# A change to a kernel

A Trainium2 kernel in raw Bass. Each change is traced through the code before it is run; then its result is given, and at the end why.

## The inputs

From the reference program:

~~~python
D_MODEL = 1024
BATCH = 1
SEQ = 512
DEPTH = 2
HEAD_DIM = 64
BLK = 128
NEG = -1e30
RMS_EPS = 1e-6
FOX_HEADS = 8
DIL_HEADS = 8
DIL_BRANCHES = ((128, 1), (512, 4), (2048, 16))
MLA_HEADS = 8
MLA_Q_RANK = 384
MLA_KV_RANK = 256
MLA_NOPE = 64
MLA_ROPE = 32
MLA_V = 64
ROPE_THETA = 10000.0
SWA_Q_HEADS = 8
SWA_KV_HEADS = 2
SWA_WINDOW = 128
N_GROUPS = 4
EXPERTS_PER_GROUP = 8
N_EXPERTS = N_GROUPS * EXPERTS_PER_GROUP
EXPERT_TOPK = 2
D_EXPERT = 256
EVEN_SPLIT = [FOX_HEADS * HEAD_DIM] * 3 + [FOX_HEADS] + [DIL_HEADS * HEAD_DIM] * 3
EVEN_IN = sum(EVEN_SPLIT)
EVEN_MIX = (FOX_HEADS + DIL_HEADS) * HEAD_DIM
ODD_SPLIT = [MLA_Q_RANK, MLA_KV_RANK, MLA_ROPE, SWA_Q_HEADS * HEAD_DIM, SWA_KV_HEADS * HEAD_DIM, SWA_KV_HEADS * HEAD_DIM]
ODD_IN = sum(ODD_SPLIT)
ODD_MIX = MLA_HEADS * MLA_V + SWA_Q_HEADS * HEAD_DIM
N_EVEN = (DEPTH + 1) // 2
N_ODD = DEPTH // 2
kernel_name = "hybrid_fox_dilated_mla_swa_hmoe"
F32 = jnp.float32
_drawn_inputs = setup_inputs
def setup_inputs(seed: int = 0) -> dict:
    key = jax.random.key(seed)
    ks = jax.random.split(key, 24)
    def nrm(k, shape, scale):
        return scale * jax.random.normal(k, shape, F32)
    def gain(k, shape):
        return 1.0 + 0.01 * jax.random.normal(k, shape, F32)
    return {
        "x": nrm(ks[0], (BATCH, SEQ, D_MODEL), 1.0),
        "attn_norm": gain(ks[1], (DEPTH, D_MODEL)),
        "ffn_norm": gain(ks[2], (DEPTH, D_MODEL)),
        "final_norm": gain(ks[3], (D_MODEL,)),
        "e_w_in": nrm(ks[4], (N_EVEN, D_MODEL, EVEN_IN), D_MODEL ** -0.5),
        "e_b_f": jax.random.uniform(ks[5], (N_EVEN, FOX_HEADS), F32, 1.0, 4.0),
        "e_w_out": nrm(ks[6], (N_EVEN, EVEN_MIX, D_MODEL), EVEN_MIX ** -0.5),
        "o_w_in": nrm(ks[7], (N_ODD, D_MODEL, ODD_IN), D_MODEL ** -0.5),
        "o_q_norm": gain(ks[8], (N_ODD, MLA_Q_RANK)),
        "o_kv_norm": gain(ks[9], (N_ODD, MLA_KV_RANK)),
        "o_w_uq": nrm(ks[10], (N_ODD, MLA_Q_RANK, MLA_HEADS * (MLA_NOPE + MLA_ROPE)), MLA_Q_RANK ** -0.5),
        "o_w_ukv": nrm(ks[11], (N_ODD, MLA_KV_RANK, MLA_HEADS * (MLA_NOPE + MLA_V)), MLA_KV_RANK ** -0.5),
        "o_sinks": nrm(ks[12], (N_ODD, SWA_Q_HEADS), 1.0),
        "o_w_out": nrm(ks[13], (N_ODD, ODD_MIX, D_MODEL), ODD_MIX ** -0.5),
        "moe_w_group": nrm(ks[14], (DEPTH, D_MODEL, N_GROUPS), D_MODEL ** -0.5),
        "moe_b_group": nrm(ks[15], (DEPTH, N_GROUPS), 0.01),
        "moe_w_router": nrm(ks[16], (DEPTH, D_MODEL, N_EXPERTS), D_MODEL ** -0.5),
        "moe_b_router": nrm(ks[17], (DEPTH, N_EXPERTS), 0.01),
        "moe_w_gate": nrm(ks[18], (DEPTH, N_GROUPS, EXPERTS_PER_GROUP, D_MODEL, D_EXPERT), D_MODEL ** -0.5),
        "moe_w_up": nrm(ks[19], (DEPTH, N_GROUPS, EXPERTS_PER_GROUP, D_MODEL, D_EXPERT), D_MODEL ** -0.5),
        "moe_w_down": nrm(ks[20], (DEPTH, N_GROUPS, EXPERTS_PER_GROUP, D_EXPERT, D_MODEL), D_EXPERT ** -0.5),
    }
def setup_inputs(seed=0):
    import zlib
    import numpy as np
    out = dict(_drawn_inputs(seed))
    spreads = {}
    factors = {'final_norm': 36.074,
     'o_q_norm': 5.558,
     'o_kv_norm': 4.512,
     'moe_b_group': 3.225,
     'o_sinks': 8.0}
    for name, (base, spread) in spreads.items():
        noise = np.random.default_rng([zlib.crc32(name.encode()), seed]).standard_normal(out[name].shape)
        drawn = base * np.exp(spread * noise) if base else spread * noise
        out[name] = __import__('jax').numpy.asarray(drawn.astype(out[name].dtype))
    for name, factor in factors.items():
        out[name] = (out[name] * factor).astype(out[name].dtype)
    return out
~~~

## The kernel

This version passes the check below. Parts that the changes do not touch are left out, as marked.

~~~python
import concourse.bass as bass
from concourse import mybir
from contextlib import ExitStack
import numpy as np
DM, S, C = 1024, 512, 4
KD = DM // 128
H, HD = 8, 64
NE, DE, SLOTS = 32, 256, 64
QR, KVR, NOPE, ROPE = 384, 256, 64, 32
OOB = 1 << 20
BIG = 1e30
MAXOV = (2 * S - 1) // SLOTS
C_ID, C_TRI, C_ONE, C_IOTA, C_TOK, C_OOB, C_THR, C_EPS, C_RANK = 0, 128, 256, 384, 416, 432, 433, 440, 441
C_SLOT = C_RANK + 128
# ... lines 15 to 17 left out
def shape_constants():
# ... lines 19 to 31 left out
    for k in range(2):
        t[:, C_TOK + 4 * k:C_TOK + 4 * k + 4] = 2 * tok
        t[:, C_TOK + 8 + 4 * k:C_TOK + 12 + 4 * k] = 2 * (2 * tok + k)
        for q in range(2):
            at = C_SLOT + 8 * q + 4 * k
# ... lines 37 to 61 left out
    return {"const_table": t, "const_aug": aug.reshape(4, H * S), "const_qrot": qrot,
            "const_krot": krot.reshape(128, 128)}
def trunk(nc, x, attn_norm, ffn_norm, final_norm, e_w_in, e_b_f, e_w_out, o_w_in, o_q_norm, o_kv_norm,
          o_w_uq, o_w_ukv, o_sinks, o_w_out, moe_w_group, moe_b_group, moe_w_router, moe_b_router,
          moe_w_gate, moe_w_up, moe_w_down, const_table, const_aug, const_qrot, const_krot, out):
    f32, i32 = mybir.dt.float32, mybir.dt.int32
    ALU, ACT = mybir.AluOpType, mybir.ActivationFunctionType
    X = mybir.AxisListType.X
# ... lines 70 to 75 stand in the diff
    wd_v = [moe_w_down[l].rearrange("g e (p c) d -> (g e) p (c d)", p=128) for l in range(2)]
# ... lines 77 to 81 left out
    FOX0, ZF0, DIL0 = 0, 3 * fw, 3 * fw + H
# ... lines 83 to 88 stand in the diff
    def slot_of(e):
# ... lines 90 to 92 left out
    OCCUPANTS = {b: [] for b in ("W0", "W1", "W2", "W3", "Q", "K", "oT", "D0", "D1", "D2", "D3", "D4", "T0", "T1", "VP", "W0b")}
    for n in range(6):
        OCCUPANTS[f"W{n % 4}"].append(("even", n))
    for lay in range(2):
# ... lines 97 to 107 left out
    FIRST_KEY = {f: [0] * 4 for f in (DIL, FOX, MLA)}
    FIRST_KEY[SWA] = [0, 0, 1, 2]
    MASK = {DIL: (C_DIL, 512), FOX: (C_CAUSAL, 512), MLA: (C_CAUSAL, 512), SWA: (C_SWA, 256)}
# ... lines 111 to 117 left out
    with ctx:
        def sb(name, shape, dt=f32):
            return ctx.enter_context(nc.sbuf_tensor(name, shape, dt))
        def sem(name):
            return ctx.enter_context(nc.semaphore(name))
        h = sb("h", [128, C, DM])
        hnT = sb("hnT", [128, KD, S])
        Q = sb("Q", [128, H, S])
        K = sb("K", [128, H, S])
        oT = sb("oT", [128, KD, S])
        V = sb("V", [128, C, 512])
        W = [sb(f"W{i}", [128, 4096]) for i in range(4)]
# ... lines 130 to 132 left out
        small = sb("small", [128, 520])
# ... lines 134 to 146 left out
        bank = [ctx.enter_context(nc.psum_tensor(f"bank{i}", [128, 512], f32)) for i in range(8)]
        ident = cst[:, C_ID:C_ID + 128]
        iota = cst[:, C_IOTA:C_IOTA + 32]
        hn_row = Q[:, :, :].rearrange("p h s -> p (h s)").rearrange("p (c d) -> p c d", c=C)
        flatQ = Q[:, :, :].rearrange("p h s -> p (h s)")
        flatK = K[:, :, :].rearrange("p h s -> p (h s)")
        flatV = V[:, :, :].rearrange("p c s -> p (c s)")
        flatO = oT[:, :, :].rearrange("p k s -> p (k s)")
        flatT = hnT[:, :, :].rearrange("p k s -> p (k s)")
        BUF = {"W0": W[0][:, :], "W1": W[1][:, :], "W2": W[2][:, :], "W3": W[3][:, :], "Q": flatQ, "K": flatK,
# ... lines 157 to 169 left out
        Xg = [flatK[:, 512 * i:512 * i + 512] for i in range(4)]
# ... lines 171 to 174 left out
        Y = [flatK[:, 3072:3584], flatK[:, 3584:4096]]
# ... lines 176 to 178 left out
        gidx, sidx = small[:, 388:420].bitcast(i32), small[:, 420:452].bitcast(i32)
# ... lines 180 to 182 left out
        orec, oidx = small[:, 508:512].bitcast(i32), small[:, 512:514].bitcast(i32)
# ... lines 184 to 186 left out
        junk = flatV[:, 0:1024]
        PTs = [PT[:, :], D[2][:, 640:1920]]
        pt_bank = [3, 4, 6, 7]
        cq_row = flatK[:, 1024:3712].rearrange("p (c n) -> p c n", c=C)
# ... lines 191 to 193 left out
        qkv_gain = P[:, 1, 0:QR + KVR]
# ... lines 195 to 201 stand in the diff
        rank_hot32 = flatK[:, 3072:4096].rearrange("p (n r) -> p n r", n=2 * C)
        facts = PT[:, 0:256].bitcast(f16).rearrange("p (n q e) -> p n q e", n=2 * C, q=2)
        wfacts = PT[:, 256:768].rearrange("p (n q e) -> p n q e", n=2 * C, q=2)
        def r(at, *dims):
            n = int(np.prod(dims))
            v = flatP[:, at:at + n]
# ... lines 208 to 234 left out
        s_yhalf = sem("second_choices_loaded")
# ... lines 236 to 240 left out
        s_nt = sem("norm_transposed")
        s_ntA = sem("norm_t_out_act")
        s_ntV = sem("norm_t_out_dve")
# ... lines 244 to 285 left out
        s_wf = sem("slot_weights_spread")
# ... lines 287 to 293 stand in the diff
        s_gu = sem("gate_up_done")
# ... lines 295 to 298 left out
        s_y = sem("down_done")
        s_ye = sem("down_out")
# ... lines 301 to 308 stand in the diff
        s_av = sem("act_order")
# ... lines 310 to 319 left out
        def _(sp):
# ... lines 321 to 324 left out
            def load_cols(buf, dst, src, c0, width):
                sp.dma_start(dst, src[:, :, c0:c0 + width]).then_inc(s_ld[buf], 48)
            def w_tile(n):
                return W[n][:, :].rearrange("p (k n) -> p k n", k=KD)
            def load_expert(lay, w, gate_up, down, done, down_done):
                for v, part, count in ((wg_v[lay], 0, 16), (wu_v[lay], 1, 32)):
                    dst = gate_up[part].rearrange("p (h x) -> p h x", h=2)
                    sp.dma_start(dst, v[bass.ds(w, 1), :, :, :].rearrange("a p h x -> (a p) h x"))\
                      .then_inc(done, count)
                sp.dma_start(down, wd_v[lay][bass.ds(w, 1), :, :].rearrange("a p x -> (a p) x"))\
                  .then_inc(down_done, 16)
            def load_half(lay, e, part):
                gate_up, _, done, _ = expert_slot(lay, e)
                sp.dma_start(gate_up[part].rearrange("p (h x) -> p h x", h=2), (wg_v, wu_v)[part][lay][e])\
                  .then_inc(done[0], 16 if slot_of(e) == 6 or not part else 32)
# ... lines 340 to 342 left out
            def load_down(lay, e):
                _, down, _, done = expert_slot(lay, e)
                sp.dma_start(down, wd_v[lay][e]).then_inc(done[0], 16)
# ... lines 346 to 351 stand in the diff
                sp.wait_ge(s_og, 8 * lay + 4)
                load_gate_up(lay, 4)
                rows = h_dram[lay].rearrange("(s h) d -> s (h d)", h=2)
                for c in range(C):
                    sp.wait_ge(s_oga, 8 * lay + 5 + c)
                    sp.dma_start(rows[128 * c:128 * c + 128, :], h[:, c, :]).then_inc(s_hst, 16)
# ... lines 358 to 366 left out
            def experts(lay):
                base = NE * lay
                for e in range(NSLOT, NE):
                    sp.wait_ge(s_gu, base + slot_before(e) + 1)
                    load_gate_up(lay, e)
                    if e > NSLOT:
                        sp.wait_ge(s_y, base + slot_before(e - 1) + 1)
                        load_down(lay, e - 1)
                sp.wait_ge(s_y, base + slot_before(NE - 1) + 1)
                load_down(lay, NE - 1)
            def further_tiles(lay):
# ... lines 378 to 380 left out
                with sp.If(n_over > 0):
                    sp.wait_ge(s_y, NE * (lay + 1))
                    with sp.Fori(0, n_over) as o:
# ... lines 384 to 386 left out
                        load_expert(lay, ex, GATE_UP["W0"], D[0][:, :], o_["loaded"], o_["down"])
                        tv = tab_dram[lay].rearrange("(r e) w -> r (e w)", e=NE)
                        for half in range(2):
                            sp.dma_start(orec[64 * half:64 * half + 64, :],
# ... lines 391 to 411 stand in the diff
            load_cols("W0", w_tile(0), ewin_v, EVEN_COLS[4], 512)
            for e in (0, 1, 6):
                load_down(0, e)
            sp.wait_ge(s_pj, 8)
            load_cols("W1", w_tile(1), ewin_v, EVEN_COLS[5], 512)
            sp.wait_ge(s_pj, 12)
# ... lines 418 to 423 stand in the diff
            load_gate_up(0, 2)
            sp.wait_ge(s_pj, 24)
            load_gate_up(0, 3)
            load_down(0, 4)
# ... lines 428 to 439 stand in the diff
                sp.dma_start(odd_tile[4][:, k, :, 0:96],
                             o_w_uq[0, 128 * k:128 * k + 128, :].rearrange("p (h n) -> p h n", h=H))\
# ... lines 442 to 449 stand in the diff
            load_gate_up(1, 1)
# ... lines 451 to 454 left out
            load_down(1, 4)
# ... lines 456 to 463 stand in the diff
            sp.wait_ge(s_out, 16 * C)
        @block.gpsimd
        def _(pool):
            order = [0]
            last_half_row = pool.to_reg(2 * S - 1)
            last_result = pool.to_reg(4 * S - 1)
            def then(ins):
                order[0] += 1
                ins.then_inc(s_pl, 1)
                pool.wait_ge(s_pl, order[0])
            def hold(at=1):
                return nc.gpsimd.tensor_tensor(turn[:, at:at + 1], turn[:, 0:1], turn[:, 0:1], ALU.add)
            def load_gain(v):
                src = final_norm.rearrange("(a n) -> a n", a=1) if v else attn_norm[0:1, :]
                pool.dma_start(gain, src.partition_broadcast(128).rearrange("a b n -> a (b n)")).then_inc(s_gain, 16)
# ... lines 479 to 483 left out
            def alibi_rows(kv_heads):
                pool.dma_start(Q[64:66, :, :].rearrange("p h s -> p (h s)"), const_aug[0:2, :]).then_inc(s_aug, 16)
                pool.dma_start(K[64:66, 0:kv_heads, :].rearrange("p h s -> p (h s)"),
                               const_aug[2:4, 0:kv_heads * S]).then_inc(s_aug, 16)
            def routing(lay):
# ... lines 489 to 491 left out
                pool.dma_start(rbias[:, 0:4], moe_b_group[lay:lay + 1, :].partition_broadcast(128)
                               .rearrange("a b n -> a (b n)")).then_inc(s_small, 16)
                pool.dma_start(rbias[:, 4:36], moe_b_router[lay:lay + 1, :].partition_broadcast(128)
# ... lines 495 to 498 left out
            def gather(lay, dst, idx_col, done):
# ... lines 500 to 507 stand in the diff
            def expert_rows(lay):
                base = NE * lay
                pool.wait_ge(s_idx, lay + 1)
# ... lines 511 to 526 stand in the diff
                            pool.dma_start(gain_t, attn_norm[1].rearrange("(k p) -> p k", p=128),
                                           allow_slow_non_contiguous=True).then_inc(s_gain, 16)
                            pool.dma_start(qkv_gain[:, 0:QR], o_q_norm[0:1, :].partition_broadcast(128)
                                           .rearrange("a b n -> a (b n)")).then_inc(s_small, 16)
# ... lines 531 to 548 stand in the diff
                                                in_=rec[:, 4 * kc:4 * kc + 4], in_offset=None,
                                                bounds_check=S * NE - 1, oob_is_err=False).then_inc(o_["table"], 16)
                    pool.wait_ge(o_["table"], 32 * C)
                    hold(3).then_inc(o_["out"], 1)
                    with pool.Fori(0, n_over) as o:
                        pool.wait_ge(o_["indices"], o + 1)
                        hold()
# ... lines 556 to 566 stand in the diff
            for i in range(2):
# ... lines 568 to 570 left out
            pool.dma_start(Q[65:66, :, :].rearrange("p h s -> p (h s)"), const_aug[2:3, :]).then_inc(s_aug, 16)
            pool.dma_start(Q[64:65, :, :].rearrange("p h s -> p (h s)"), c_dram[1:2, :]).then_inc(s_aug, 16)
            pool.dma_start(K[65:66, :, :].rearrange("p h s -> p (h s)"), c_dram[0:1, :]).then_inc(s_aug, 16)
# ... lines 574 to 576 left out
            pool.wait_ge(s_yadd, C)
# ... lines 578 to 597 left out
        def _(pe):
# ... lines 599 to 609 left out
            def transpose_normed(c):
                pe.wait_ge(s_hn, c + 1)
                for half in range(2):
                    if c:
                        pe.wait_ge((s_ntA, s_ntV)[half], c)
                    for kk in range(4):
                        k = 4 * half + kk
                        last = nc.tensor.transpose(bank[3 + half][:, 128 * kk:128 * kk + 128],
                                                   hn_row[:, c, 128 * k:128 * k + 128], ident)
                    last.then_inc(s_nt, 1)
# ... lines 620 to 629 stand in the diff
                pe.wait_ge(s_ntA, 4 * (v // 2) + 4)
                pe.wait_ge(s_ntV, 4 * (v // 2) + 4)
# ... lines 632 to 641 left out
            def project_rows(w, ready, c0, width, per_group, chunks=range(C)):
                pe.wait_ge(*ready)
                for c in chunks:
                    if c % per_group == 0:
                        b = group_start()
                    at = (c % per_group) * width
# ... lines 648 to 666 left out
            def transposes(f, u):
                g = H * f + u
                pe.wait_ge(s_nrm, 4 * g + 4)
                for j in range(4):
                    if g:
                        pe.wait_ge((s_teA, s_teV)[j % 2], 2 * g - 1 + j // 2)
                    for a, i in enumerate(q_chunks(f, j)):
                        at = p_col(f, i) + 128 * (j - FIRST_KEY[f][i])
# ... lines 675 to 814 left out
            def gate_up(e2, w):
                for half in range(2):
                    for k in range(4):
                        xt = XT[e2][:, 128 * k + 64 * half:128 * k + 64 * half + 64]
                        at = 1024 * half + 256 * k
# ... lines 820 to 829 left out
            def down(e2, d):
# ... lines 831 to 836 left out
            def experts(lay):
# ... lines 838 to 840 left out
                def finish(e):
# ... lines 842 to 844 left out
                    if base + e >= 2:
                        pe.wait_ge(s_ye, base + e - 1)
                    down(e % 2, d).then_inc(s_y, 1)
                for e in range(NE):
# ... lines 849 to 851 left out
                    gate_up(e % 2, w).then_inc(s_gu, 1)
                    if e + 1 < NE:
                        pe.wait_ge(s_g[(e + 1) % 4], 16 * (8 * lay + (e + 1) // 4 + 1))
                        transpose_rows((e + 1) % 2, Xg[(e + 1) % 4]).then_inc(s_xt, 1)
# ... lines 856 to 862 left out
            def further_tiles(lay):
                o_ = ov[lay]
# ... lines 865 to 870 stand in the diff
                        pe.wait_ge(o_["loaded"], o * 48 + 48)
# ... lines 872 to 874 left out
                        hidden_transposes(0).then_inc(o_["ht"], 1)
# ... lines 876 to 881 stand in the diff
            project_features(*even_tile(0), 4)
            pe.wait_ge(s_small, 16)
            for k in range(KD):
                last = nc.tensor.matmul(bank[5][0:8, :], zf_w[:, k, :], hnT[:, k, :], start=(k == 0), stop=(k == KD - 1))
# ... lines 886 to 894 left out
            attention(FOX, 24)
# ... lines 896 to 902 stand in the diff
            transpose_scaled(0)
# ... lines 904 to 946 left out
            for c in range(C):
                b = group_start()
                for k in range(2):
                    last = nc.tensor.matmul(b[:, :].rearrange("p (h n) -> p h n", h=H),
                                            hnT[:, 3 + k, 128 * c:128 * c + 128], ukv[:, k, :, 64:128],
                                            start=(k == 0), stop=(k == 1))
                last.then_inc(s_pj, 1)
            attention(MLA, 52)
# ... lines 955 to 960 stand in the diff
            group = [0]
            def then(ins):
                order[0] += 1
                ins.then_inc(s_av, 1)
                act.wait_ge(s_av, order[0])
# ... lines 966 to 1007 left out
            def norm_out(c):
                act.wait_ge(s_nt, 2 * c + 1)
                nc.scalar.activation(hnT[:, 0:4, 128 * c:128 * c + 128],
                                     bank[3][:, :].rearrange("p (k t) -> p k t", k=4), ACT.Copy).then_inc(s_ntA, 1)
            def norm_out_scaled(c):
                if c == 0:
# ... lines 1014 to 1020 stand in the diff
                g = group[0]
# ... lines 1022 to 1156 left out
        def _(dve):
            order = [0]
            group = [0]
            def then(ins):
                order[0] += 1
                ins.then_inc(s_dv, 1)
                dve.wait_ge(s_dv, order[0])
# ... lines 1164 to 1166 left out
            def norm_chunk(v, c):
                root_inverse(v, c)
                if c == 0:
                    dve.wait_ge(s_gain, 16 * (v // 2 + 1))
                nc.vector.scalar_tensor_tensor(hn_row[:, c, :], h[:, c, :], rstd[:, c:c + 1], gain,
                                               ALU.mult, ALU.mult).then_inc(s_hn, 1)
            def norm_out(c):
                dve.wait_ge(s_nt, 2 * c + 2)
                nc.vector.tensor_copy(hnT[:, 4:8, 128 * c:128 * c + 128],
                                      bank[4][:, :].rearrange("p (k t) -> p k t", k=4)).then_inc(s_ntV, 1)
            def root_chunk(c):
                root_inverse(2, c)
                nc.vector.tensor_scalar(root_diag[c], ident, rstd[:, c:c + 1], None, ALU.mult).then_inc(s_hn, 1)
            def norm_out_scaled(c):
                if c == 0:
# ... lines 1182 to 1188 stand in the diff
                g = group[0]
# ... lines 1190 to 1192 left out
            def features_out(dst, scale, heads):
                for hh in range(1, heads, 2):
                    b = next_group()
                    nc.vector.tensor_scalar(dst[0:64, hh, :], b[64:128, :], scale, None, ALU.mult).then_inc(s_pjV, 1)
# ... lines 1197 to 1200 left out
            def masks(f, u):
# ... lines 1202 to 1204 left out
                at, width = MASK[f]
# ... lines 1206 to 1213 left out
            def normalise(f, u):
                g = H * f + u
                dve.wait_ge(s_exp, 4 * g + 4)
                sums = slice(4 * (g % 2), 4 * (g % 2) + 4)
# ... lines 1218 to 1247 left out
            def mixer_add(lay):
                def add(half, c):
                    g = 8 * lay + 4 * half + c
                    dve.wait_ge(s_og, g + 1)
                    part = h[:, c, 512 * half:512 * half + 512]
# ... lines 1253 to 1285 left out
                def place(c):
                    dve.wait_ge(s_rank, 4 * lay + c + 1)
                    for k in range(2):
                        ins = nc.vector.tensor_tensor_reduce(out=pick[k], in0=bank[7][:, 32 * c:32 * c + 32],
# ... lines 1290 to 1292 left out
                    for k in range(2):
                        ins = nc.vector.tensor_scalar(rank_hot[:, C * k + c, :], cst[:, C_RANK:C_RANK + 128],
                                                      rpos[k][:, c:c + 1], None, ALU.is_equal)
                    ins.then_inc(s_facts, 1)
# ... lines 1297 to 1313 left out
            def routing(lay):
                dve.wait_ge(s_slots, lay + 1)
                for q, idx in enumerate((gidx, sidx)):
# ... lines 1317 to 1322 stand in the diff
                  .then_inc(s_rsub, 1)
                dve.wait_ge(s_rexp, lay + 1)
                then(nc.vector.tensor_reduce(gsum, gexp, X, ALU.add))
                nc.vector.tensor_scalar(esum, ed, 1.0, None, ALU.add)
                then(nc.vector.reciprocal(gw, gsum))
                then(nc.vector.reciprocal(einv, esum))
                then(nc.vector.tensor_tensor(wgt[:, 0, :], einv, gw, ALU.mult))
                then(nc.vector.tensor_tensor(wgt[:, 1, :], wgt[:, 0, :], ed, ALU.mult))
                then(nc.vector.tensor_tensor(wroot, wgt, rstd[:, 0:C].unsqueeze(1).to_broadcast([128, 2, C]), ALU.mult))
# ... lines 1332 to 1335 left out
                for k in range(2):
                    then(nc.vector.tensor_tensor(epick, oh[k], iota.unsqueeze(1).to_broadcast([128, C, NE]), ALU.mult))
                    ins = nc.vector.tensor_reduce(epos[k], epick, X, ALU.add)
                    if k == 0:
                        then(ins)
                ins.then_inc(s_pfree, 1)
            def spread_ranks(lay):
                for k in range(2):
                    ins = nc.vector.tensor_tensor(rank_hot32[:, C * k:C * k + C, :],
# ... lines 1345 to 1347 left out
            def records(lay):
# ... lines 1349 to 1355 left out
                for k in range(2):
                    ins = nc.vector.scalar_tensor_tensor(rslot[k], rpos[k], float(NE), epos[k], ALU.mult, ALU.add)
# ... lines 1358 to 1385 left out
            def indices(gather_idx, scatter_idx, records, done):
                half = cst[:, C_OOB:C_OOB + 1]
                nc.vector.tensor_scalar(gather_idx, records[:, :, 0], half, -float(OOB), ALU.add, ALU.add)
                nc.vector.tensor_scalar(scatter_idx, records[:, :, 1], half, -float(OOB), ALU.add, ALU.add)\
                  .then_inc(done, 1)
            def hidden(e2, weight, done):
                nc.vector.scalar_tensor_tensor(hid[e2][64:128, :], bank[2 + e2][64:128, 0:256], weight,
                                               sil[e2][64:128, :], ALU.mult, ALU.mult).then_inc(done, 1)
            def rows_in(e2, done):
                nc.vector.tensor_tensor(XT[e2].rearrange("p (k h t) -> p k h t", k=4, h=2),
                                        bank[e2][:, :].rearrange("p (k h t) -> p k h t", k=4, h=2),
                                        rows_gain.rearrange("p h k -> p k h").unsqueeze(3).to_broadcast([128, 4, 2, 64]),
                                        ALU.mult).then_inc(done, 1)
            def experts(lay):
                base = NE * lay
                dve.wait_ge(s_xt, base + 1)
                rows_in(0, s_xte)
                spread_ranks(lay)
# ... lines 1404 to 1410 stand in the diff
                        dve.wait_ge(s_xt, base + 2)
# ... lines 1412 to 1417 left out
                    if 0 < e < NE - 1:
                        dve.wait_ge(s_xt, base + e + 2)
# ... lines 1420 to 1422 left out
                    if e == 1:
# ... lines 1424 to 1435 stand in the diff
                        dve.wait_ge(o_["xt"], o + 1)
                        rows_in(0, o_["xte"])
# ... lines 1438 to 1473 stand in the diff
                if c:
# ... lines 1475 to 1478 left out
            nc.vector.tensor_scalar(sinks[:, H:2 * H], sinks[:, 0:H], -1.0, None, ALU.mult)
            dve.wait_ge(s_zf, 1)
            nc.vector.tensor_scalar(zf[0], bank[5][0:8, :], bf_sb[:, 0:1], None, ALU.add).then_inc(s_zfv, 1)
            dve.wait_ge(s_zfv, 1)
            nc.vector.scalar_tensor_tensor(zf[1], zf[0], -1.0, zf[0], ALU.mult, ALU.min).then_inc(s_zfv, 1)
            dve.wait_ge(s_zfa, 1)
            nc.vector.scalar_tensor_tensor(zf[0], zf[0], 0.0, zf[1], ALU.min, ALU.subtract).then_inc(s_zfv, 1)
            dve.wait_ge(s_zfv, 3)
            then(nc.vector.memset(zf[1], 0.0))
            nc.vector.tensor_tensor_scan(zf[2], zf[0], zf[1], 0.0, ALU.add, ALU.add).then_inc(s_zfv, 1)
            dve.wait_ge(s_zfv, 4)
            nc.vector.tensor_scalar(zf[3], zf[2], -1.0, None, ALU.mult).then_inc(s_zfv, 1)
# ... lines 1491 to 1571 left out
~~~

## The check

Each version is built for the chip and then run in the instruction-level simulator with its race detector on. The run must end, and the outputs must be finite and agree with the reference within bounds. A version can fail by a data race, a semaphore race, a deadlock, NaN or inf, wrong values, a read of memory that it has not written, or a refusal by the build. The simulator fills memory that was never written with NaN and refuses most reads of bytes that still belong to an earlier tile.

## Change 1, to the kernel above

~~~diff
--- before.py
+++ after.py
@@ -70,6 +70,7 @@
     h_dram = [nc.dram_tensor(f"rows{l}", (2 * S, DM // 2), f32, kind="Internal").ap() for l in range(2)]
     tab_dram = [nc.dram_tensor(f"expert_table{l}", (S * NE, 4), i32, kind="Internal").ap() for l in range(2)]
     c_dram = nc.dram_tensor("forget_sums", (2, H * S), f32, kind="Internal").ap()
+    over_dram = [nc.dram_tensor(f"further_rows{l}", (2 * 2 * S, DM // 2), f32, kind="Internal").ap() for l in range(2)]
     y_dram = [nc.dram_tensor(f"expert_rows{l}", (2 * 2 * S, DM // 2), f32, kind="Internal").ap() for l in range(2)]
     wg_v = [moe_w_gate[l].rearrange("g e (h p k) f -> (g e) p h (k f)", h=2, p=128) for l in range(2)]
     wu_v = [moe_w_up[l].rearrange("g e (h p k) f -> (g e) p h (k f)", h=2, p=128) for l in range(2)]
@@ -83,6 +84,8 @@
     EVEN_COLS = [DIL0, DIL0 + fw, DIL0 + 2 * fw, FOX0, FOX0 + fw, FOX0 + 2 * fw]
     QS0 = QR + KVR + ROPE
     KS0 = QS0 + fw
+    LATE = (NE - 2, NE - 1)
+    SCATTERED = NE - 2
     NSLOT = 7
     SLOT_W = [("W2", "W3", "W0", "W1", "Q", "oT", "VP"), ("W2", "W3", "W1", "W0", "Q", "oT", "VP")]
     SLOT_D = ("D0", "D1", "D3", "D2", "T1", "T0", "D4")
@@ -195,7 +198,11 @@
         qrot = P[:, 0, 640:1152]
         krot_in = P[:, 1, QR + KVR:QR + KVR + 128]
         krot = krot_in.rearrange("p (a c n) -> p a c n", a=2, c=C)
-        y_in = [flatQ[:, 0:2048], flatK[:, 0:2048], flatQ[:, 2048:4096], flatK[:, 2048:4096]]
+        y_in = [flatV, BUF["T1"], BUF["T0"], BUF["D4"]]
+        late_tok = small[:, 514:516]
+        token_row = flatQ[:, 0:512]
+        late_hot = flatQ[:, 3072:4096].rearrange("p (j t) -> p j t", j=2)
+        late_bank = [(0, 1), (7, 6), (2, 3), (4, 5)]
         tab_init = Xg[1].bitcast(i32)
         f16 = mybir.dt.float16
         rank_hot = P[:, 0, 0:512].bitcast(f16).rearrange("p (n r) -> p n r", n=2 * C)
@@ -287,7 +294,6 @@
         s_ws = sem("slot_weights_summed")
         s_wt = sem("slot_weights_out")
         s_ncell = sem("further_tiles_listed")
-        s_slot0 = sem("further_tiles_over")
         s_g = [sem(f"rows_gathered{i}") for i in range(4)]
         s_xt = sem("rows_transposed")
         s_xte = sem("rows_t_out")
@@ -301,8 +307,13 @@
         s_sc = [sem(f"rows_scattered{i}") for i in range(2)]
         ov = [{n: sem(f"further{l}_{n}") for n in
                ("loaded", "records", "indices", "gathered", "xt", "xte", "gu", "sil", "hid", "ht", "hte",
-                "y", "ye", "down", "scattered", "out", "init", "table")} for l in range(2)]
+                "y", "ye", "down", "scattered", "out", "init", "table", "rows", "added")} for l in range(2)]
         s_yld = [sem(f"expert_rows_loaded{c}") for c in range(C)]
+        s_kzero = sem("zeros_made")
+        s_zero = sem("expert_rows_zeroed")
+        s_pos = sem("token_numbers_loaded")
+        s_hot = sem("late_one_hots")
+        s_late = sem("late_rows_combined")
         s_yadd = sem("expert_rows_added")
         s_out = sem("output_stored")
         s_dv = sem("dve_order")
@@ -346,6 +357,7 @@
             def before_routing(lay, w_out):
                 sp.wait_ge(s_qk, 64 * (lay + 1))
                 load_cols("Q", flatQ.rearrange("p (k n) -> p k n", k=KD), w_out, 0, 512)
+                sp.wait_ge(s_zero, 32)
                 load_cols("K", flatK.rearrange("p (k n) -> p k n", k=KD), w_out, 512, 512)
                 sp.wait_ge(s_pv, 8 * (lay + 1))
                 load_down(lay, 3)
@@ -391,21 +403,32 @@
                                          tv[bass.ds(sp.snap(rk * SLOTS), SLOTS), bass.ds(sp.snap(ex * 4), 4)])\
                               .then_inc(o_["records"], 16)
                     sp.wait_ge(o_["out"], n_over + 2)
-                    sp.sem_inc(s_slot0, 1)
+                    rows = over_dram[lay].rearrange("(s f) d -> s (f d)", f=4)
+                    for c in range(C):
+                        if c:
+                            sp.wait_ge(o_["added"], 2 * c)
+                        sp.dma_start(W[3][:, 0:2 * DM], rows[128 * c:128 * c + 128, :]).then_inc(o_["rows"], 16)
+                    sp.wait_ge(o_["added"], 2 * C)
             sp.wait_ge(s_gain, 16)
             for half in range(2):
                 sp.dma_start(W[0][:, :].rearrange("p (k n) -> p k n", k=KD)[:, :, 256 * half:256 * half + 256],
                              ewin_v[:, :, DIL0 + 256 * half:DIL0 + 256 * half + 256])\
                   .then_inc((s_half, s_ld["W0"])[half], (16, 48)[half])
             sp.dma_start(cst[:, C_MASKS:C_END], const_table[:, C_MASKS:C_END]).then_inc(s_masks, 16)
-            def load_expert_rows(lay):
-                for i in range(2):
-                    sp.wait_ge(s_sc[i], 16 * 16 * (lay + 1))
+            def load_expert_rows(lay, c):
+                if c == 0:
+                    for i in range(2):
+                        sp.wait_ge(s_sc[i], 8 * SCATTERED * (lay + 1))
+                    sp.wait_ge(s_y, NE * lay + 21)
                 y = y_dram[lay].rearrange("(s f) d -> s (f d)", f=4)
-                sp.dma_start(y_in[0][:, 0:DM], y[0:128, 0:DM]).then_inc(s_yld[0], 16)
-                sp.dma_start(y_in[0][:, DM:2 * DM], y[0:128, DM:2 * DM]).then_inc(s_yhalf, 16)
-                for c in range(1, C):
+                if c == 0:
+                    sp.dma_start(y_in[0][:, 0:DM], y[0:128, 0:DM]).then_inc(s_yld[0], 16)
+                    sp.dma_start(y_in[0][:, DM:2 * DM], y[0:128, DM:2 * DM]).then_inc(s_yhalf, 16)
+                else:
                     sp.dma_start(y_in[c], y[128 * c:128 * c + 128, :]).then_inc(s_yld[c], 16)
+            def zero_expert_rows(lay):
+                zeros = K[96:128, :, :].rearrange("p h s -> p (h s)").unsqueeze(1).to_broadcast([32, 8, 4096])
+                sp.dma_start(y_dram[lay].rearrange("(n p r) d -> p n (r d)", n=8, p=32), zeros).then_inc(s_zero, 16)
             for n in range(1, 4):
                 load_cols(f"W{n}", w_tile(n), ewin_v, EVEN_COLS[n], 512)
             sp.wait_ge(s_pj, 4)
@@ -418,6 +441,9 @@
             load_gate_up(0, 0)
             sp.wait_ge(s_pj, 16)
             load_gate_up(0, 1)
+            sp.wait_ge(s_kzero, 1)
+            for lay in range(2):
+                zero_expert_rows(lay)
             sp.wait_ge(s_cst, 32)
             load_down(0, 2)
             sp.wait_ge(s_pj, 20)
@@ -428,12 +454,15 @@
             load_down(0, 5)
             before_routing(0, ewout_v)
             experts(0)
-            sp.wait_ge(s_gu, 20)
+            for c in (0, 1):
+                load_expert_rows(0, c)
             load_cols("oT", odd_tile[0], owin_v, 0, 512)
+            for c in (2, 3):
+                load_expert_rows(0, c)
             sp.wait_ge(s_gu, 30)
             load_cols("W2", odd_tile[1], owin_v, 512, QR + KVR + ROPE - 512)
             further_tiles(0)
-            load_expert_rows(0)
+            sp.wait_ge(s_gu, 32)
             load_cols("W3", odd_tile[2], owin_v, QS0, 512)
             load_cols("W0", odd_tile[3], owin_v, KS0, 256)
             for k in range(3):
@@ -442,8 +471,11 @@
                   .then_inc(s_ld["W1"], 16)
             sp.dma_start(W[0][:, 2048:4096].rearrange("p (k n) -> p k n", k=2),
                          o_w_ukv.rearrange("a (k p) n -> p (a k) n", p=128)).then_inc(s_ld["W0b"], 48)
-            for e in (0, 1, 6, 2):
+            sp.wait_ge(s_y, 32)
+            for e in (0, 1, 2):
                 load_down(1, e)
+            sp.wait_ge(s_yadd, C)
+            load_down(1, 6)
             sp.wait_ge(s_pj, 30)
             load_gate_up(1, 0)
             sp.wait_ge(s_pj, 34)
@@ -456,8 +488,9 @@
             load_down(1, 5)
             before_routing(1, owout_v)
             experts(1)
+            for c in range(C):
+                load_expert_rows(1, c)
             further_tiles(1)
-            load_expert_rows(1)
             for c in range(C):
                 sp.wait_ge(s_hn, 8 + c + 1)
                 sp.dma_start(out[0, 128 * c:128 * c + 128, :], hn_row[:, c, :]).then_inc(s_out, 16)
@@ -500,8 +533,8 @@
                 pool.indirect_dma_start(out=dst, out_offset=None, in_=h_dram[lay],
                                         in_offset=bass.IndirectOffsetOnAxis(ap=idx_col, axis=0),
                                         bounds_check=last_half_row, oob_is_err=False).then_inc(done, 16)
-            def scatter(lay, src, idx_col, done):
-                pool.indirect_dma_start(out=y_dram[lay],
+            def scatter(lay, rows, src, idx_col, done):
+                pool.indirect_dma_start(out=rows[lay],
                                         out_offset=bass.IndirectOffsetOnAxis(ap=idx_col, axis=0),
                                         in_=src, in_offset=None,
                                         bounds_check=last_result, oob_is_err=False).then_inc(done, 16)
@@ -511,16 +544,19 @@
                 pool.wait_ge(s_hst, 64 * (lay + 1))
                 for e in range(4):
                     gather(lay, Xg[e], gidx[:, e:e + 1], s_g[e])
-                for e in range(NE + 1):
+                pool.wait_ge(s_zero, 32)
+                for e in range(NE):
                     if e + 4 < NE:
                         pool.wait_ge(s_xt, base + e + 1)
                         gather(lay, Xg[e % 4], gidx[:, e + 4:e + 5], s_g[e % 4])
-                    if e:
+                    if 0 < e <= SCATTERED:
                         pool.wait_ge(s_ye, base + e)
-                        scatter(lay, Y[(e - 1) % 2], sidx[:, e - 1:e], s_sc[(e - 1) % 2])
+                        scatter(lay, y_dram, Y[(e - 1) % 2], sidx[:, e - 1:e], s_sc[(e - 1) % 2])
                     if e == 24:
                         pool.wait_ge(s_ncell, lay + 1)
                         pool.wait_ge(s_gu, base + 21)
+                        pool.dma_start(token_row, const_aug[3:4, 0:S].partition_broadcast(128)
+                                       .rearrange("a b n -> a (b n)")).then_inc(s_pos, 16)
                         if lay:
                             load_gain(4)
                         else:
@@ -531,18 +567,21 @@
                             pool.dma_start(qkv_gain[:, QR:QR + KVR], o_kv_norm[0:1, :].partition_broadcast(128)
                                            .rearrange("a b n -> a (b n)")).then_inc(s_small, 16)
                             pool.dma_start(krot_in, const_krot).then_inc(s_small, 16)
-                for s in range(2):
-                    pool.wait_ge(s_sc[s], 16 * 16 * (lay + 1))
             def further_tiles(lay):
                 o_ = ov[lay]
                 pool.wait_ge(s_ncell, lay + 1)
                 n_over = pool.value_load(ncells[0:1, 0:1], min_val=0, max_val=MAXOV)
                 with pool.If(n_over > 0):
+                    pool.wait_ge(s_xt, NE * (lay + 1))
+                    nc.gpsimd.memset(Xg[3], 0.0)
                     nc.gpsimd.memset(tab_init, OOB).then_inc(o_["out"], 1)
                     pool.wait_ge(o_["out"], 1)
+                    pool.dma_start(over_dram[lay].rearrange("(n p) d -> p n d", p=128),
+                                   Xg[3].unsqueeze(1).to_broadcast([128, 16, 512])).then_inc(o_["init"], 16)
+                    pool.wait_ge(o_["init"], 16)
                     pool.dma_start(tab_dram[lay].rearrange("(p r) w -> p (r w)", p=128), tab_init)\
                         .then_inc(o_["init"], 16)
-                    pool.wait_ge(o_["init"], 16)
+                    pool.wait_ge(o_["init"], 32)
                     for kc in range(2 * C):
                         pool.indirect_dma_start(out=tab_dram[lay],
                                                 out_offset=bass.IndirectOffsetOnAxis(ap=slot[:, kc:kc + 1], axis=0),
@@ -556,11 +595,12 @@
                         gather(lay, Xg[0], oidx[:, 0:1], o_["gathered"])
                         pool.wait_ge(o_["ye"], o + 1)
                         hold(2)
-                        scatter(lay, Y[0], oidx[:, 1:2], o_["scattered"])
+                        scatter(lay, over_dram, Xg[2], oidx[:, 1:2], o_["scattered"])
                         pool.wait_ge(o_["scattered"], o * 16 + 16)
                         hold(3).then_inc(o_["out"], 1)
             pool.dma_start(zf_w, ewin_v[:, :, ZF0:ZF0 + H]).then_inc(s_small, 16)
-            then(nc.gpsimd.memset(K[64:128, :, :], 0.0))
+            nc.gpsimd.memset(K[64:128, :, :], 0.0).then_inc(s_kzero, 1)
+            pool.wait_ge(s_kzero, 1)
             pool.wait_ge(s_nt, 8)
             alibi_rows(H)
             pool.wait_ge(s_zfv, 5)
@@ -620,10 +660,11 @@
             def transpose_scaled(c):
                 pe.wait_ge(s_hn, C + c + 1)
                 for half in range(2):
-                    pe.wait_ge((s_ntA, s_ntV)[half], C + c)
+                    if c:
+                        pe.wait_ge((s_ntA, s_ntV)[half], C + c)
                     for kk in range(4):
                         k = 4 * half + kk
-                        last = nc.tensor.matmul(bank[3 + half][:, 128 * kk:128 * kk + 128],
+                        last = nc.tensor.matmul(bank[half][:, 128 * kk:128 * kk + 128],
                                                 h[:, c, 128 * k:128 * k + 128], root_diag[c], start=True, stop=True)
                     last.then_inc(s_nt, 1)
             def norm_ready(v):
@@ -865,6 +906,7 @@
                 pe.wait_ge(s_ncell, lay + 1)
                 n_over = pe.value_load(ncells[0:1, 0:1], min_val=0, max_val=MAXOV)
                 with pe.If(n_over > 0):
+                    pe.wait_ge(s_ye, NE * (lay + 1))
                     with pe.Fori(0, n_over) as o:
                         pe.wait_ge(o_["gathered"], o * 16 + 16)
                         transpose_rows(0, Xg[0]).then_inc(o_["xt"], 1)
@@ -876,6 +918,29 @@
                         pe.wait_ge(o_["hte"], o + 1)
                         pe.wait_ge(o_["down"], o * 16 + 16)
                         down(0, D[0]).then_inc(o_["y"], 1)
+            def late_rows(lay):
+                for c in range(C):
+                    pe.wait_ge(s_hot, lay + 1)
+                    if c == 3:
+                        pe.wait_ge(s_yadd, C * lay + 1)
+                    sums = (1,) if lay and c < 3 else (0, 1) if lay else ()
+                    for j, e in enumerate(LATE):
+                        pe.wait_ge(s_ye, NE * lay + e + 1)
+                        for half in range(2):
+                            at = slice(64 * half, 64 * half + 64)
+                            last = nc.tensor.matmul(bank[late_bank[c][half]][:, :],
+                                                    late_hot[at, j, 128 * c:128 * c + 128], Y[e % 2][at, :],
+                                                    start=(j == 0), stop=(j == 1 and not sums))
+                    for k in sums:
+                        if c == 0 and k:
+                            pe.wait_ge(s_yhalf, 16 * (lay + 1))
+                        else:
+                            pe.wait_ge(s_yld[c], 16 * (lay + 1))
+                        for half in range(2):
+                            at = DM * k + 512 * half
+                            last = nc.tensor.matmul(bank[late_bank[c][half]][:, :], ident, y_in[c][:, at:at + 512],
+                                                    start=False, stop=(k == sums[-1]))
+                    last.then_inc(s_late, 1)
             for c in range(C):
                 transpose_normed(c)
             norm_ready(0)
@@ -896,7 +961,10 @@
             mixer_out(0)
             experts(0)
             further_tiles(0)
+            late_rows(0)
             def latent_rows(c):
+                if c == 0:
+                    pe.wait_ge(s_yadd, 2)
                 pe.wait_ge(s_ntA, 4 + c + 1)
                 pe.wait_ge(s_ntV, 4 + c + 1)
                 project_rows(*odd_cols(0, "oT"), 0, 512, 1, [c])
@@ -955,6 +1023,7 @@
             mixer_out(1)
             experts(1)
             further_tiles(1)
+            late_rows(1)
         @block.scalar
         def _(act):
             order = [0]
@@ -1014,7 +1083,7 @@
                     act.wait_ge(s_gain, 32)
                 act.wait_ge(s_nt, 2 * C + 2 * c + 1)
                 for k in range(4):
-                    ins = nc.scalar.activation(hnT[:, k, 128 * c:128 * c + 128], bank[3][:, 128 * k:128 * k + 128],
+                    ins = nc.scalar.activation(hnT[:, k, 128 * c:128 * c + 128], bank[0][:, 128 * k:128 * k + 128],
                                                ACT.Copy, scale=gain_t[:, k:k + 1])
                 ins.then_inc(s_ntA, 1)
             def next_group():
@@ -1182,7 +1251,7 @@
                     dve.wait_ge(s_gain, 32)
                 dve.wait_ge(s_nt, 2 * C + 2 * c + 2)
                 nc.vector.tensor_tensor(hnT[:, 4:8, 128 * c:128 * c + 128],
-                                        bank[4][:, :].rearrange("p (k t) -> p k t", k=4),
+                                        bank[1][:, :].rearrange("p (k t) -> p k t", k=4),
                                         gain_t[:, 4:8].unsqueeze(2).to_broadcast([128, 4, 128]),
                                         ALU.mult).then_inc(s_ntV, 1)
             def next_group():
@@ -1317,6 +1386,7 @@
                     ins = nc.vector.tensor_scalar(idx, bank[5][:, NE * q:NE * q + NE],
                                                   cst[:, C_FIRST + q:C_FIRST + q + 1], None, ALU.add)
                 ins.then_inc(s_idx, 1)
+                nc.vector.tensor_scalar(late_tok, bank[5][:, SCATTERED:NE], 0.5, None, ALU.mult)
                 glog, best = lg[:, :, 0:4], [escan[k][:, :, NE - 1] for k in range(2)]
                 nc.vector.tensor_tensor(ed, best[1], best[0], ALU.subtract)
                 nc.vector.tensor_tensor(gexp, glog, gscan[:, :, 3:4].to_broadcast([128, C, 4]), ALU.subtract)\
@@ -1404,7 +1474,7 @@
                 def finish(e):
                     dve.wait_ge(s_y, base + e + 1)
                     if base + e >= 2:
-                        dve.wait_ge(s_sc[e % 2], 16 * (16 * lay + e // 2))
+                        dve.wait_ge(s_sc[e % 2], 16 * (SCATTERED // 2 * lay + e // 2))
                     nc.vector.tensor_copy(Y[e % 2], bank[5 + e % 2][:, :]).then_inc(s_ye, 1)
                 for e in range(NE):
                     if e == 0:
@@ -1424,12 +1494,17 @@
                         records(lay)
                     if 1 <= e <= 4:
                         list_further_tiles(lay, e - 1)
+                    if e == 27:
+                        dve.wait_ge(s_pos, 16 * (lay + 1))
+                        for j in range(2):
+                            ins = nc.vector.tensor_scalar(late_hot[:, j, :], token_row, late_tok[:, j:j + 1],
+                                                          float(S // 2), ALU.subtract, ALU.is_equal)
+                        ins.then_inc(s_hot, 1)
                 finish(NE - 1)
             def further_tiles(lay):
                 o_ = ov[lay]
                 n_over = dve.value_load(ncells[0:1, 0:1], min_val=0, max_val=MAXOV)
                 with dve.If(n_over > 0):
-                    dve.wait_ge(s_sc[0], 16 * 16 * (lay + 1))
                     with dve.Fori(0, n_over) as o:
                         dve.wait_ge(o_["records"], o * 32 + 32)
                         indices(oidx[:, 0:1], oidx[:, 1:2], orec.unsqueeze(1), o_["indices"])
@@ -1438,36 +1513,59 @@
                         dve.wait_ge(o_["sil"], o + 1)
                         hidden(0, orec.bitcast(f32)[64:128, 2:3], o_["hid"])
                         dve.wait_ge(o_["y"], o + 1)
-                        nc.vector.tensor_copy(Y[0], bank[5][:, :]).then_inc(o_["ye"], 1)
+                        nc.vector.tensor_copy(Xg[2], bank[5][:, :]).then_inc(o_["ye"], 1)
+                    for c in range(C):
+                        dve.wait_ge(o_["rows"], 16 * (c + 1))
+                        for k in range(2):
+                            nc.vector.tensor_tensor(h[:, c, :], h[:, c, :], W[3][:, DM * k:DM * k + DM], ALU.add)\
+                                .then_inc(o_["added"], 1)
+                            dve.wait_ge(o_["added"], 2 * c + k + 1)
             def add_expert_rows(lay):
                 def add_row(c, k):
-                    if k == 0:
+                    if c == 0 and k:
+                        dve.wait_ge(s_yhalf, 16 * (lay + 1))
+                    else:
                         dve.wait_ge(s_yld[c], 16 * (lay + 1))
-                    elif c == 0:
-                        dve.wait_ge(s_yhalf, 16 * (lay + 1))
-                    ins = nc.vector.tensor_tensor(h[:, c, :], h[:, c, :], y_in[c][:, DM * k:DM * k + DM], ALU.add)
-                    if k == 0:
-                        then(ins)
-                    else:
-                        ins.then_inc(s_yadd, 1)
-                def normed(c):
-                    if lay:
-                        norm_chunk(4, c)
-                    else:
-                        root_chunk(c)
-                add_row(0, 0)
-                add_row(0, 1)
-                for c in range(C):
-                    if c + 1 < C:
-                        add_row(c + 1, 0)
-                    normed(c)
-                    if c + 1 < C:
-                        add_row(c + 1, 1)
-                    if lay == 0 and c == 0:
-                        norm_out_scaled(0)
+                    then(nc.vector.tensor_tensor(h[:, c, :], h[:, c, :], y_in[c][:, DM * k:DM * k + DM], ALU.add))
+                def add_late(c):
+                    dve.wait_ge(s_late, C * lay + c + 1)
+                    for half in range(2):
+                        part = h[:, c, 512 * half:512 * half + 512]
+                        ins = nc.vector.tensor_tensor(part, bank[late_bank[c][half]][:, :], part, ALU.add)
+                    ins.then_inc(s_yadd, 1)
                 if lay == 0:
-                    for c in range(1, C):
-                        norm_out_scaled(c)
+                    add_row(0, 0)
+                    add_row(0, 1)
+                    add_late(0)
+                    add_row(1, 0)
+                    root_chunk(0)
+                    add_row(1, 1)
+                    add_late(1)
+                    norm_out_scaled(0)
+                    add_row(2, 0)
+                    root_chunk(1)
+                    add_row(2, 1)
+                    add_late(2)
+                    add_row(3, 0)
+                    root_chunk(2)
+                    add_row(3, 1)
+                    add_late(3)
+                    norm_out_scaled(1)
+                    root_chunk(3)
+                    norm_out_scaled(2)
+                    norm_out_scaled(3)
+                if lay == 1:
+                    add_row(0, 0)
+                    add_late(0)
+                    add_row(1, 0)
+                    norm_chunk(4, 0)
+                    add_late(1)
+                    add_row(2, 0)
+                    norm_chunk(4, 1)
+                    add_late(2)
+                    norm_chunk(4, 2)
+                    add_late(3)
+                    norm_chunk(4, 3)
             dve.wait_ge(s_const, 16)
             for c in range(C):
                 norm_chunk(0, c)
~~~

### Trace

1. Hunks in order.
 - New `over_dram`; `LATE = (30, 31)`, `SCATTERED = 30`.
 - `y_in` moves to `flatV, T1, T0, D4`. New `late_tok` (small 514:516), `token_row` (flatQ 0:512), `late_hot` (flatQ 3072:4096), `late_bank`.
 - Semaphores: `s_slot0` goes; `rows`, `added`, `s_kzero`, `s_zero`, `s_pos`, `s_hot`, `s_late` arrive.
 - SP: K load waits `s_zero`; overflow rows go through W[3]; expert rows load per chunk; zero DMAs; waits move.
 - Pool: 30 scatters, token row DMA, overflow init, `s_kzero`.
 - PE: `transpose_scaled` moves to banks 0/1; `late_rows` added; waits in `further_tiles` and `latent_rows`.
 - ACT: reads bank 0. DVE: bank 1, `late_tok`, one-hots, overflow adds, reordered `add_expert_rows`.

2. Scatter counts. Pool scatters for `0 < e <= SCATTERED`, so e-1 is 0..29: 15 per semaphore, 240. SP waits `8 * SCATTERED * (lay + 1)` = 240, then 480. `finish(30)` waits 16*(0+15) = 240, meaning scatter 28 has landed. In layer 1, `finish(0)` waits 240 and `finish(2)` waits 256. All are reachable and exact. Y[0] and Y[1] then hold experts 30 and 31 until layer 1.

3. Zero fill. Rows of `y_dram` not scattered must read zero. `memset(K[64:128, :, :], 0.0)` raises `s_kzero`; SP waits 1 and sends K[96:128] as [32, 8, 4096]. The destination is 8*32*8 = 2048 rows of 512, so shapes match. Could K change first? The visible writes to K's upper rows are 64:66, and the K weight load waits `s_zero` 32. Scatters wait 32 as well. The two DMAs sharing one semaphore are awaited only at their full total; the Trainium skill's DMA page warns that with two DMAs in flight on one semaphore a lower count can pass before one of them has landed. Closed.

4. Are the `y_in` buffers free? `SLOT_D` gives T1, T0, D4 to slots 4, 5, 6, and slot 6's gate weights are in VP. `slot_of` is left out, but the old wait of 20 before the `oT` load fits slot 5 ending at expert 19, and Pool's wait of 21 before writing P fits slot 6 ending at 20. SP waits `s_y` `NE * lay + 21`, which covers all three and V. `load_down(1, 6)` into D4 now waits `s_yadd` C, after chunk 3 is consumed. Closed on that reading.

5. `junk` is `flatV[:, 0:1024]`, now also chunk 0's rows. The sum of squares of chunk 0 needs the finished h, signalled by `s_yadd` from `add_late(0)`. In layer 0 DVE reads both halves of V before that. In layer 1 PE reads V's second half, and `add_late(0)` waits `s_late`. Closed if the left-out ACT wait is on `s_yadd`, which completion of h demands.

6. T1 and T0 appear to be halves of `hnT` (BUF lines left out). DVE's `norm_out_scaled(0)` writes hnT 4:8; it follows `add_row(1, 1)`, so T1 is already read. ACT's copy writes hnT 0:4, T0 under the natural naming, while DVE reads T0 in `add_row(2, 0)` and `add_row(2, 1)`. ACT's printed waits are `s_gain` and `s_nt`; PE can give `s_nt` 9 after `root_chunk(0)`, which precedes `add_row(2, 0)`. Does anything hold ACT? Its call site is left out. If ACT takes the squares of chunk 2 first, `s_yadd` 3 closes it; otherwise it is a race. This stays open.

7. PSUM in `late_rows`. Chunk 0 uses banks 0/1: the last `rows_in` was awaited before gate/up of 31. Chunk 1 uses 7/6: bank 6's copy is covered by `s_ye` 32, waited in chunk 0. Chunk 2 uses 2/3, read by `hidden` before the last down. Chunk 3 uses 4/5; bank 5 after overflow is read by DVE, and `s_yadd` `C * lay + 1` follows that read in DVE order. The two 64-row halves write different banks, so the row-tile warning in the Trainium skill's PSUM page is met. Each bank starts at j = 0 and nothing else opens a group in it.

8. `transpose_scaled(0)` writes banks 0/1 after `s_hn` 5, and `root_chunk(0)` follows `add_late(0)`, so those banks are drained. Later chunks wait `s_ntA` and `s_ntV`. `latent_rows(0)` waits `s_yadd` 2, draining 7/6; the group banks are left out. `latent_rows(1)` needs `s_ntV` 6, after `add_late(3)`.

9. One-hot values. The test is token_row - late_tok == 256, with late_tok half of the uncorrected index. Empty slots give 0 and must gather out of bounds, so an offset of at least 1024 is implied; with 1024, late_tok = tok - 512 and token_row must be tok - 256. An empty slot would then need token_row 256, which is outside -256..255. This is self-consistent with centred positions; the `const_aug` lines are left out. Y of empty slots is finite stale data times zero.

10. `late_tok` reads bank 5 after the `s_idx` increment. Slot weights and `down(0)` depend on later DVE work, so PE writes to bank 5 along those paths follow. Column 514:516 fits in 520. `token_row` waits `s_gu` 21, and Q's slot 4 ended earlier. At e = 27 DVE has passed the finishes that Pool's trip 24 needs (`s_ye` 24, `s_xt` 25), so `s_pos` arrives.

11. Overflow path. Init semaphore goes 16 then 32, each waited. The Xg[3] memset waits all transposes and precedes the second memset whose completion is awaited. Scatter source is Xg[2], so Y survives. `out` totals n_over + 2. SP loads W[3] only after that; DVE adds and raises `added` to 8; SP waits 2c before each reload and 8 at the end. `s_gu` 32 precedes the W3 weight load. Closed.

12. Layer 0 DVE/PE cycle check: `add_late(0)` needs `s_late` 1; PE blocks only at c = 3 on `s_yadd` 1, which `add_late(0)` gives. `norm_out_scaled(1)` needs PE's second transpose, which needs ACT's first copy; ACT's last possible wait, `s_yadd` 4, precedes it. No cycle.

13. Layer 1 sums. Chunks 0 to 2 take k = 1 on PE and `add_row(c, 0)` on DVE; chunk 3 takes both on PE. Every row is added once. `norm_chunk(4, 3)` overwrites `late_hot` only after `s_late` 8. Pool's layer-1 alibi rows into Q and K follow `s_yadd` C.

14. Weighing: all printed counts, bank handoffs and values close. The riskiest new access is the T0 read in `add_row(2, ...)` against ACT's `hnT[:, k, ...]` write, resting on an unprinted ACT order; the reversed T1, T0 choice fits a kernel where ACT squares chunk 2 first. The riskiest printed one, reuse of bank 5, closes with `pe.wait_ge(s_yadd, C * lay + 1)`. A pass is forecast, with a data race as the main alternative.

Verdict before the run: it passes the check (chance of passing: 66 in 100).

### Result

The version failed with a data race.

~~~text
RaceCondition: Single-core race (core 0)
WRITE(hnT) without proper synchronization with prior op WRITE(hnT) that updates expert_rows_loaded2 to 16, but this WRITE only waited on expert_rows_loaded2 >= 0. The prior op is SDMA packets on HWDGE queue of SP (qSPDynamicHW) engines 0,1,2,3,4,5,6,7,8,9,10,11,12,13,14,15 (#121 on engine 0).
Prior Instruction I-249 :  SP DMACopy out=[dt.float32@hnT_set:[[4096, 128], [1, 2048]]] in=[dt.float32@expert_rows0_set+524288:[[2048, 128], [1, 2048]]] queue=qSPDynamicHW mode=Copy oob_is_err=True cce_op=AluOpType.bypass single_packet=False ant_dge_precooked=True  update:S[expert_rows_loaded2]+=16
Current Instruction I-5883 : ACT Activation wait:S[norm_transposed]>=9 out=[dt.float32@hnT_set:[[4096, 128], [1, 128]]] in=[dt.float32@bank0_set:[[512, 128], [1, 128]], 0, dt.float32@P_set:[[2560, 128], [1, 1]], 0] func=ActivationFunctionType.Copy 
~~~

## Trying a fix

Step 6 left this open: the load raising `expert_rows_loaded2` fills `y_in[2]`, T0 at `hnT` offset 0, while ACT's copy waits only `norm_transposed` 9. Both `add_row(2, ...)` calls must precede `root_chunk(0)`; a new ACT wait on `s_yadd` 3 could deadlock against `root_chunk(1)`.

~~~diff
--- before.py
+++ after.py
@@ -1539,11 +1539,11 @@
                     add_late(0)
                     add_row(1, 0)
+                    add_row(2, 0)
+                    add_row(2, 1)
                     root_chunk(0)
                     add_row(1, 1)
                     add_late(1)
                     norm_out_scaled(0)
-                    add_row(2, 0)
                     root_chunk(1)
-                    add_row(2, 1)
                     add_late(2)
                     add_row(3, 0)
~~~

DVE then awaits `s_yld[2]` and both reads of T0 before `root_chunk(0)` raises `s_hn` 5, which PE needs for `s_nt` 9, so ACT's write follows load and reads. The moved adds wait only on SP's load, which needs nothing from `root_chunk(0)`, so no cycle appears; no count changes. T1 is still read before DVE overwrites it. The remaining risk is a second fault in unprinted parts: the group banks, the place of `root_diag` or D4, or ACT's `junk` write. Chance of passing: 77 in 100.

The patched version passed the check.

The run confirms the new order; the patched version was not run on a chip. It cures the fault: `root_chunk(0)`, and PE and ACT behind it, now wait for chunk 2's rows. "Both `add_row(2, ...)` calls must precede `root_chunk(0)`" is too strong: an ACT wait behind those adds would order them too. The deadlock feared from it is a guess at ACT's left-out call order.

## Why change 1 failed

The deciding rule is the checker's: an SP DMA's write and an engine's later write to the same bytes need a wait between them, whatever a reader of those bytes waits for later. In the kernel before the change, `y_in` lay in `flatQ` and `flatK`, so ACT's write met no expert-row DMA.

A chip could be harmed: a late DMA destroys normed columns, and an early one has its rows overwritten before DVE adds them. Not run.

The trace in hindsight. Step 6 reached the right buffer and the right ACT write, then left the pair open, because ACT's call site is left out. It looked only at DVE's read, not at the DMA's own write, which is the pair reported.

Step 14 then took the reversed order of T1 and T0 in `y_in` as a sign that ACT squares chunk 2 first. The order of a list makes no engine wait, and the message shows that ACT had no such wait. Swapping the two entries would not have helped in the order of the failing version. If T1 is `hnT[:, 4:8, :]`, as step 6 took it from left-out lines, it would then take chunk 2, and `norm_out_scaled(0)` would write it before `add_row(2, 0)` waits `s_yld[2]`. T0 would take chunk 1, and `root_chunk(0)` would release PE, and so ACT, before `add_row(1, 1)` reads it, unless ACT's left-out order holds it behind chunk 1. The patched version keeps the list and moves the adds instead.

To carry over. When a DMA destination moves into a buffer that another engine rewrites, follow that writer's waits back to the DMA's own completion semaphore and to its last reader. A reader that waits later on a third engine orders neither.
